# Tensor engine schedule in the expert loop: placing the spread of the next head's indices and gates among the current head's accumulation matmuls

A Trainium2 kernel in raw Bass, reviewed for correctness before it was run.

## The reference

~~~python
import math
import jax, jax.numpy as jnp
from jax import lax
import numpy as np
D_MODEL = 1024
BATCH = 1
SEQ = 128
DEPTH = 1
DEC_BATCH = 1
DEC_SEQ = 512
PAST_LEN = 128
GRID_W = 64
D_SSM = D_MODEL // 2
SSM_CH = 16
N_SSM_GROUPS = D_SSM // SSM_CH
SSM_STATE = 64
D_CONV = D_MODEL // 2
CONV_HEADS = 8
CONV_WIDTH = 3
D_MIX = D_SSM + D_CONV
D_IN = D_SSM + 3 * D_CONV
N_MOD = 6
PEER_HEADS = 8
PEER_NKEYS = 128
PEER_TOPK = 16
PEER_DQ = D_MODEL // 4
N_EXPERTS = PEER_NKEYS ** 2
TOKEN_BLOCK = 128
EPS = 1e-6
kernel_name = "hybrid_s5_shortconv_peer_diffusion_step"
def rmsnorm(x, g):
    xf = x.astype(jnp.float32)
    y = xf * lax.rsqrt(jnp.mean(xf * xf, axis=-1, keepdims=True) + EPS)
    return (y * g.astype(jnp.float32)).astype(x.dtype)
def _combine(left, right):
    a1, b1 = left
    a2, b2 = right
    return a1 * a2, a2 * b1 + b2
def s5_scan(u, h0, lam_re, lam_im, log_dt, b_re, b_im, c_re, c_im, reverse):
    f32 = jnp.float32
    lam = lax.complex(lam_re.astype(f32), lam_im.astype(f32))
    dt = jnp.exp(log_dt.astype(f32))[:, None]
    a_bar = jnp.exp(lam * dt)
    b_mat = lax.complex(b_re.astype(f32), b_im.astype(f32))
    b_bar = ((a_bar - 1.0) / lam)[..., None] * b_mat
    c_mat = lax.complex(c_re.astype(f32), c_im.astype(f32))
    bu = jnp.einsum("gnp,blgp->blgn", b_bar, u.astype(f32).astype(jnp.complex64))
    a = jnp.broadcast_to(a_bar, bu.shape)
    a_cum, h = lax.associative_scan(_combine, (a, bu), reverse=reverse, axis=1)
    h = h + a_cum * h0[:, None]
    y = jnp.einsum("gpn,blgn->blgp", c_mat, h).real
    h_last = h[:, 0] if reverse else h[:, -1]
    return y, h_last
def ssm_mixer(u, h0_f, h0_b, p):
    bn, seq_len, _ = u.shape
    ug = u.reshape(bn, seq_len, N_SSM_GROUPS, SSM_CH)
    y_f, h_f = s5_scan(ug, h0_f, p["lam_re"][0], p["lam_im"][0], p["log_dt"][0], p["b_re"][0], p["b_im"][0],
                       p["c_re"][0], p["c_im"][0], reverse=False)
    y_b, h_b = s5_scan(ug, h0_b, p["lam_re"][1], p["lam_im"][1], p["log_dt"][1], p["b_re"][1], p["b_im"][1],
                       p["c_re"][1], p["c_im"][1], reverse=True)
    y = (y_f + y_b).reshape(bn, seq_len, D_SSM) + p["d_skip"].astype(jnp.float32) * u.astype(jnp.float32)
    g = jax.nn.gelu(y)
    out = g * jax.nn.sigmoid(g @ p["w_glu"].astype(jnp.float32) + p["b_glu"].astype(jnp.float32))
    return out.astype(u.dtype), h_f, h_b
def short_conv(v, w, b, rows):
    bn, seq_len, ch = v.shape
    width = seq_len // rows
    vg = v.reshape(bn, rows, width, ch)
    vp = jnp.pad(vg, ((0, 0), (0, 0), (CONV_WIDTH // 2, CONV_WIDTH // 2), (0, 0)))
    y = sum(w[k] * vp[:, :, k:k + width] for k in range(CONV_WIDTH)) + b
    return y.reshape(bn, seq_len, ch)
def token_mixer(h, h0_f, h0_b, rows, p):
    bn, seq_len, _ = h.shape
    z = h @ p["w_in"]
    u, cb, cc, ch = jnp.split(z, [D_SSM, D_SSM + D_CONV, D_SSM + 2 * D_CONV], axis=-1)
    y_ssm, h_f, h_b = ssm_mixer(u, h0_f, h0_b, p)
    y_conv = cb * short_conv(cc * ch, p["conv_w"], p["conv_b"], rows)
    g = p["out_norm_g"]
    y_ssm = rmsnorm(y_ssm, g[:D_SSM])
    hd = D_CONV // CONV_HEADS
    y_conv = rmsnorm(y_conv.reshape(bn, seq_len, CONV_HEADS, hd), g[D_SSM:].reshape(CONV_HEADS, hd))
    y = jnp.concatenate([y_ssm, y_conv.reshape(bn, seq_len, D_CONV)], axis=-1)
    return y @ p["w_out"], h_f, h_b
def peer(h, w_query, sub_keys, expert_u, expert_v):
    bn, seq_len, d = h.shape
    xs = h.reshape(-1, TOKEN_BLOCK, d)
    sk = sub_keys.astype(jnp.float32)
    def block(xb):
        q = (xb @ w_query).astype(jnp.float32).reshape(TOKEN_BLOCK, PEER_HEADS, 2, PEER_DQ // 2)
        s = jnp.einsum("thse,sne->thsn", q, sk)
        s1, i1 = lax.top_k(s[:, :, 0], PEER_TOPK)
        s2, i2 = lax.top_k(s[:, :, 1], PEER_TOPK)
        cand = (s1[..., :, None] + s2[..., None, :]).reshape(TOKEN_BLOCK, PEER_HEADS, PEER_TOPK * PEER_TOPK)
        cidx = (i1[..., :, None] * PEER_NKEYS + i2[..., None, :]).reshape(TOKEN_BLOCK, PEER_HEADS, PEER_TOPK * PEER_TOPK)
        top, pos = lax.top_k(cand, PEER_TOPK)
        idx = jnp.take_along_axis(cidx, pos, axis=-1)
        gate = jax.nn.softmax(top, axis=-1)
        hid = jnp.einsum("thkd,td->thk", expert_u[idx], xb).astype(jnp.float32)
        act = (jax.nn.gelu(hid) * gate).astype(xb.dtype)
        return jnp.einsum("thk,thkd->td", act, expert_v[idx])
    return lax.map(block, xs).reshape(bn, seq_len, d)
def modulation(cond, w_mod, b_mod):
    m = jax.nn.silu(cond.astype(jnp.float32)) @ w_mod.astype(jnp.float32) + b_mod.astype(jnp.float32)
    return jnp.split(m, N_MOD, axis=-1)
def layer(x, cond, h0_f, h0_b, rows, p):
    sh1, sc1, g1, sh2, sc2, g2 = [m.astype(x.dtype) for m in modulation(cond, p["w_mod"], p["b_mod"])]
    h = rmsnorm(x, p["norm1_g"]) * (1 + sc1) + sh1
    y, h_f, h_b = token_mixer(h, h0_f, h0_b, rows, p)
    x = x + g1 * y
    h = rmsnorm(x, p["norm2_g"]) * (1 + sc2) + sh2
    x = x + g2 * peer(h, p["w_query"], p["sub_keys"], p["expert_u"], p["expert_v"])
    return x, h_f, h_b
def setup_inputs(seed: int = 0) -> dict:
    key = jax.random.key(seed)
    ks = jax.random.split(key, 32)
    f32 = jnp.float32
    def nrm(k, shape, scale):
        return scale * jax.random.normal(k, shape, f32)
    g_shape = (DEPTH, 2, N_SSM_GROUPS, SSM_STATE)
    n_idx = jnp.arange(SSM_STATE, dtype=f32)
    return {
        "x_prompt": nrm(ks[0], (BATCH, SEQ, D_MODEL), 1.0),
        "x_sample": nrm(ks[1], (DEC_BATCH, DEC_SEQ, D_MODEL), 1.0),
        "state_ssm_re": nrm(ks[2], (DEC_BATCH, DEPTH, 2, N_SSM_GROUPS, SSM_STATE), 0.1),
        "state_ssm_im": nrm(ks[3], (DEC_BATCH, DEPTH, 2, N_SSM_GROUPS, SSM_STATE), 0.1),
        "c": nrm(ks[4], (DEC_BATCH, D_MODEL), 1.0),
        "c_ctx": nrm(ks[5], (D_MODEL,), 1.0),
        "w_mod": nrm(ks[6], (DEPTH, D_MODEL, N_MOD * D_MODEL), 0.5 * D_MODEL ** -0.5),
        "b_mod": nrm(ks[7], (DEPTH, N_MOD * D_MODEL), 0.02),
        "norm1_g": 1.0 + nrm(ks[8], (DEPTH, D_MODEL), 0.05),
        "norm2_g": 1.0 + nrm(ks[9], (DEPTH, D_MODEL), 0.05),
        "w_in": nrm(ks[10], (DEPTH, D_MODEL, D_IN), D_MODEL ** -0.5),
        "lam_re": -0.5 + nrm(ks[11], g_shape, 0.01),
        "lam_im": math.pi * n_idx + nrm(ks[12], g_shape, 0.01),
        "log_dt": jax.random.uniform(ks[13], (DEPTH, 2, N_SSM_GROUPS), f32, math.log(1e-3), math.log(1e-1)),
        "b_re": nrm(ks[14], (DEPTH, 2, N_SSM_GROUPS, SSM_STATE, SSM_CH), (2 * SSM_CH) ** -0.5),
        "b_im": nrm(ks[15], (DEPTH, 2, N_SSM_GROUPS, SSM_STATE, SSM_CH), (2 * SSM_CH) ** -0.5),
        "c_re": nrm(ks[16], (DEPTH, 2, N_SSM_GROUPS, SSM_CH, SSM_STATE), (2 * SSM_STATE) ** -0.5),
        "c_im": nrm(ks[17], (DEPTH, 2, N_SSM_GROUPS, SSM_CH, SSM_STATE), (2 * SSM_STATE) ** -0.5),
        "d_skip": nrm(ks[18], (DEPTH, D_SSM), 1.0),
        "w_glu": nrm(ks[19], (DEPTH, D_SSM, D_SSM), D_SSM ** -0.5),
        "b_glu": nrm(ks[20], (DEPTH, D_SSM), 0.02),
        "conv_w": nrm(ks[21], (DEPTH, CONV_WIDTH, D_CONV), 0.5),
        "conv_b": nrm(ks[22], (DEPTH, D_CONV), 0.02),
        "out_norm_g": 1.0 + nrm(ks[23], (DEPTH, D_MIX), 0.05),
        "w_out": nrm(ks[24], (DEPTH, D_MIX, D_MODEL), D_MIX ** -0.5),
        "w_query": nrm(ks[25], (DEPTH, D_MODEL, PEER_HEADS * PEER_DQ), D_MODEL ** -0.5),
        "sub_keys": nrm(ks[26], (DEPTH, 2, PEER_NKEYS, PEER_DQ // 2), (PEER_DQ // 2) ** -0.5),
        "expert_u": nrm(ks[27], (DEPTH, N_EXPERTS, D_MODEL), D_MODEL ** -0.5),
        "expert_v": nrm(ks[28], (DEPTH, N_EXPERTS, D_MODEL), 0.5),
        "final_norm_g": 1.0 + nrm(ks[29], (D_MODEL,), 0.05),
    }
def reference(x_prompt, x_sample, state_ssm_re, state_ssm_im, c, c_ctx, w_mod, b_mod, norm1_g, norm2_g, w_in,
              lam_re, lam_im, log_dt, b_re, b_im, c_re, c_im, d_skip, w_glu, b_glu, conv_w, conv_b,
              out_norm_g, w_out, w_query, sub_keys, expert_u, expert_v, final_norm_g):
    f32 = jnp.float32
    rows = x_sample.shape[1] // GRID_W
    xp, xs = x_prompt, x_sample
    zero_state = jnp.zeros((x_prompt.shape[0], N_SSM_GROUPS, SSM_STATE), jnp.complex64)
    ctx_states = []
    for l in range(DEPTH):
        p = {
            "w_mod": w_mod[l], "b_mod": b_mod[l], "norm1_g": norm1_g[l], "norm2_g": norm2_g[l],
            "w_in": w_in[l], "lam_re": lam_re[l], "lam_im": lam_im[l], "log_dt": log_dt[l],
            "b_re": b_re[l], "b_im": b_im[l], "c_re": c_re[l], "c_im": c_im[l], "d_skip": d_skip[l],
            "w_glu": w_glu[l], "b_glu": b_glu[l], "conv_w": conv_w[l], "conv_b": conv_b[l],
            "out_norm_g": out_norm_g[l], "w_out": w_out[l], "w_query": w_query[l], "sub_keys": sub_keys[l],
            "expert_u": expert_u[l], "expert_v": expert_v[l],
        }
        xp, h_f, h_b = layer(xp, c_ctx[None, None, :], zero_state, zero_state, 1, p)
        ctx_states.append(jnp.stack([h_f, h_b], axis=1))
        h0_f = lax.complex(state_ssm_re[:, l, 0].astype(f32), state_ssm_im[:, l, 0].astype(f32))
        h0_b = lax.complex(state_ssm_re[:, l, 1].astype(f32), state_ssm_im[:, l, 1].astype(f32))
        xs, _, _ = layer(xs, c[:, None, :], h0_f, h0_b, rows, p)
    new_state = jnp.stack(ctx_states, axis=1)
    y_prompt = rmsnorm(xp, final_norm_g)
    y_sample = rmsnorm(xs, final_norm_g)
    return (y_prompt, y_sample, new_state.real, new_state.imag)
_drawn_inputs = setup_inputs
def setup_inputs(seed=0):
    import zlib
    import numpy as np
    out = dict(_drawn_inputs(seed))
    spreads = {}
    factors = {'state_ssm_re': 4.747,
     'state_ssm_im': 4.78,
     'norm2_g': 2.813,
     'lam_re': 4.541,
     'c_re': 2.743,
     'c_im': 2.801,
     'b_glu': 8.0,
     'conv_b': 7.373,
     'out_norm_g': 3.147}
    for name, (base, spread) in spreads.items():
        noise = np.random.default_rng([zlib.crc32(name.encode()), seed]).standard_normal(out[name].shape)
        drawn = base * np.exp(spread * noise) if base else spread * noise
        out[name] = __import__('jax').numpy.asarray(drawn.astype(out[name].dtype))
    for name, factor in factors.items():
        out[name] = (out[name] * factor).astype(out[name].dtype)
    return out
~~~

## The kernel before

This version deadlocked:

~~~text
DeadlockException: Deadlock detected!
simulate(): machine quiescent with 49 timeline(s) still parked — deadlock:
  core 0 I-11618: parked on SemWait { wait: SyncWait { sync_type: semaphore, id: 179, ant_name: Some("topk_done"), wait_mode: sem_ge_imm, wait_value: Some(2), wait_reg: None }, receive_overhead_ns: 8 }
  core 0 I-14942: parked on DeviceAcquire { device: Engine { engine: DVE, component: WAIT_STAGE }, role: OTHER, parts: DeviceParts { mask: 65535, mode: 0 } }
  core 0 I-14943: parked on DeviceAcquire { device: Engine { engine: DVE, component: WAIT_STAGE }, role: OTHER, parts: DeviceParts { mask: 65535, mode: 0 } }
  core 0 I-152: parked on SemWait { wait: SyncWait { sync_type: semaphore, id: 194, ant_name: Some("out_ready"), wait_mode: sem_ge_imm, wait_value: Some(1), wait_reg: None }, receive_overhead_ns: 0 }
  core 0 I-1656: parked on DeviceAcquire { device: Engine { engine: PE, component: WAIT_STAGE }, role: OTHER, parts: DeviceParts { mask: 65535, mode: 0 } }
  core 0 I-1656: parked on SemWait { wait: SyncWait { sync_type: semaphore, id: 186, ant_name: Some("wgt_ready"), wait_mode: sem_ge_imm, wait_value: Some(3), wait_reg: None }, receive_overhead_ns: 29 }
  core 0 I-1657: parked on DeviceAcquire { device: Engine { engine: PE, component: WAIT_STAGE }, role: OTHER, parts: DeviceParts { mask: 65535, mode: 0 } }
  core 0 I-1658: parked on DeviceAcquire { device: Engine { engine: PE, component: WAIT_STAGE }, role: OTHER, parts: DeviceParts { mask: 65535, mode: 0 } }
[cut]
~~~

Parts that the change does not touch are left out, as marked.

~~~python
from contextlib import ExitStack
import concourse.bass as bass
from concourse import mybir
F32 = mybir.dt.float32
U32 = mybir.dt.uint32
I32 = mybir.dt.int32
ALU = mybir.AluOpType
ACT = mybir.ActivationFunctionType
AX = mybir.AxisListType
P = 128
D = 1024
KD = D // P
CTX = 128
LAT = 512
T = CTX + LAT
NBLK = T // P
ROW_W = 64
DS = D // 2
DC = D // 2
KS = DS // P
GC = 16
NG = DS // GC
NPAIR = NG // 2
NS = 64
Q = 8
NCC = CTX // Q
NCL = LAT // Q
NCH = NCC + NCL
NQ = 2 * NPAIR
NLAG = 2 * Q - 1
NMOD = 6
NMT = NMOD * KD
MCH = 2
HEADS = 8
TOPK = 16
NKEY = 128
DQ = 256
SLOTS = 8
TG = 32
NTG = P // TG
EPS = 1e-6
NEG = -3.0e38
TWO_PI = 6.283185307179586
PI_IN = 3.1415925
# ... lines 45 to 47 left out
COL_BMOD = 0
COL_N1 = COL_BMOD + NMT
COL_N2 = COL_N1 + KD
COL_NF = COL_N2 + KD
COL_BGLU = COL_NF + KD
COL_CW = COL_BGLU + KS
COL_CB = COL_CW + 3 * KS
COL_OG = COL_CB + KS
NCOL = COL_OG + KD
# ... lines 57 to 66 left out
def build(nc, xT, condT, cols, w_mod, w_u, w_tiles, w_o, ssm, bc, dskip, skT, w_query, table, y_out, st_out, kfull):
    ctx = ExitStack()
    with ctx:
        def sb(name, shape, dt=F32):
            return ctx.enter_context(nc.sbuf_tensor(name, shape, dt))
        def sem(name):
            return ctx.enter_context(nc.semaphore(name))
        bank = [ctx.enter_context(nc.psum_tensor(f"bank{i}", [P, 512], F32)) for i in range(8)]
# ... lines 75 to 80 left out
        Y = hT_r[0:NCH, 0:Q * DS].rearrange("p (t c) -> p t c", t=Q)
# ... lines 82 to 84 left out
        BP = [r[:, 0:4096].rearrange("p (r q s c) -> p r q s c", r=2, q=NPAIR, s=Q) for r in (x_r, mix_r)]
# ... lines 86 to 91 left out
        BPT = r1[:, 0:8192].rearrange("p (q r n) -> p q r n", q=NQ, r=2)
        CP = r1[:, 8192:17408].rearrange("p (r q j c) -> p r q j c", r=2, q=NQ, j=Q + 1)
        M = r1[:, 0:4096].rearrange("p (g x) -> p g x", g=NG)
# ... lines 95 to 99 left out
        U = r2[:, 4096:4096 + NG * NCH].rearrange("p (g c) -> p g c", g=NG)
        HH = r2[:, 8192:8192 + NCH * 64].rearrange("p (c r d q) -> p c r d q", c=NCH, r=2, d=2)
# ... lines 102 to 147 left out
        AR = sb("AR", [P, 2, NQ])
        AI = sb("AI", [P, 2, NQ])
# ... lines 150 to 253 left out
        NM_BODY = NM2 // KS
        assert NM2 % KS == 0 and NM_BODY == 4
        MOD_AT = [None, 0, 2]
        NCONV = 3 * KS
        CP_POOL = 20
# ... lines 259 to 262 left out
        NORM_AT = [1, 3, 5, 6]
        TOPK_AT = 4
        ACC = [(0, 1), (6, 7)]
        NALL = NBLK * HEADS
        @block.sync
        def _(sp):
            w_mod_v = w_mod.rearrange("(k p) m -> p k m", p=P)
            CW = MCH * P
# ... lines 271 to 291 left out
            for i in range(KS):
                for r in range(3):
                    n = 3 * i + r
                    chunk = NM1 + i * NM_BODY + 2 * r
                    if r and chunk < NMT // MCH:
                        mod_load(chunk)
                        mod_load(chunk + 1)
# ... lines 299 to 323 left out
        def _(pe):
# ... lines 325 to 370 left out
            for s in range(0, Q, 2):
                if s >= 4:
                    pe.wait_ge(u_ev, s - 2)
                for k in range(KD):
                    if s == 0:
                        pe.wait_ge(h_ready, k + 1)
                    if s == 2 and k < KD // 2:
                        turn_input(2 * k)
                        turn_input(2 * k + 1)
                    if s == 4:
                        turn_input(8 + k)
                    for e in range(2):
                        last = mm(bank[(s + e + 2) % 4][0:NCH, :], hT[:, k, s + e:T:Q], wu[:, k, :], start=(k == 0), stop=(k == KD - 1))
                        if k == KD - 1:
                            last.then_inc(u_mm, 1)
            pe.wait_ge(u_ev, Q)
            for g4 in range(NG // 4):
                if g4 >= 2:
                    pe.wait_ge(ut_ev, g4 - 1)
                for j in range(4):
                    g = 4 * g4 + j
                    last = nc.tensor.transpose(bank[2 + g4 % 2][:, j * NCH:(j + 1) * NCH], uc[:, g, :, :].rearrange("p s c -> p (s c)"), ident[0:NCH, 0:NCH])
                last.then_inc(ut_mm, 1)
            pe.wait_ge(ut_ev, NG // 4)
            pe.wait_ge(bpt_ev, 16)
            for g in range(16):
                if g >= 2:
                    pe.wait_ge(s_ev, g - 1)
                for j in range(2):
                    q = 2 * g + j
                    for r in range(2):
                        for a in range(2):
                            last = mm(bank[4 + g % 2][64 * a:64 * a + 64, (2 * j + r) * NCH:(2 * j + r + 1) * NCH],
                                      BPT[:, q, r, 64 * a:64 * a + 64], U[:, 2 * (q % NPAIR) + a, :], start=True, stop=True)
                last.then_inc(s_mm, 1)
            pe.wait_ge(bb_ready, 2)
            pe.wait_ge(cp_ready, 2)
            for g in range(8):
                d = g // 4
                if g >= 2:
                    pe.wait_ge(k_ev, g - 1)
                for j in range(4):
                    q = d * NPAIR + (g % 4) * 4 + j
                    for r in range(2):
                        last = mm(bank[2 + g % 2][0:2 * GC, j * P:(j + 1) * P], Bd[:, r, q, :],
                                  CP[:, r, q, d:d + Q, :].rearrange("p j c -> p (j c)"), start=(r == 0), stop=(r == 1))
                last.then_inc(k_mm, 1)
            def tile(w, kt, src, b0, b1):
                for k in range(kt):
                    mm(bank[b0][:, :], w[:, k, :], src[:, k, CTX:T], start=(k == 0), stop=(k == kt - 1))
                for k in range(kt):
                    last = mm(bank[b1][:, 0:CTX], w[:, k, :], src[:, k, 0:CTX], start=(k == 0), stop=(k == kt - 1))
                last.then_inc(z_mm, 1)
            pe.wait_ge(k_ev, 8)
            pe.wait_ge(s_ev, 16)
            with nc.tensor.Fori(0, KS // 2) as i2:
                for e in range(2):
                    i = i2 * 2 + e
                    for r in range(3):
                        j = MOD_AT[r]
                        if j is not None:
                            mod_pair(i * (NM_BODY // 2) + (NM1 // 2 + j // 2), i * NM_BODY + (NM1 + j))
                        pe.wait_ge((cc_ev, ch_ev, cb_ev)[r], i + 1)
                        n = 3 * e + r
                        pe.wait_ge(wt_in[n % 2], i2 * 48 + (n // 2 + 1) * 16)
                        tile(wt[:, n % 2, :, :], KD, hT, r, 3 + r)
                        if j is not None:
                            for a in range(2):
                                mod_turn(i * NM_BODY + (NM1 + j + a), a)
            pe.wait_ge(ld_m, 16 * Q)
            pe.wait_ge(hb_ready, 2)
            pe.wait_ge(cc_ev, KS + 1)
            pe.wait_ge(ch_ev, KS + 1)
            pe.wait_ge(mod_free, NMT // MCH + 2)
            for g4 in range(NG // 4):
                if g4 >= 2:
                    pe.wait_ge(y_ev, g4 - 1)
                a = g4 % 2
                for j in range(4):
                    pr = 4 * (g4 // 2) + j
                    g = 2 * pr + a
                    out = bank[g4 % 2][0:NCH, j * P:(j + 1) * P]
                    mm(out, U[:, g, :], M[:, g, :], start=True, stop=False)
                    rows_a = slice(64 * a, 64 * a + 64)
                    for r in range(2):
                        mm(out, HH[rows_a, :, r, 0, pr], CP[rows_a, r, pr, 1:Q + 1, :].rearrange("p j c -> p (j c)"),
                           start=False, stop=False)
                        last = mm(out, Hb[rows_a, :, r, pr], CP[rows_a, r, NPAIR + pr, 0:Q, :].rearrange("p j c -> p (j c)"),
                                  start=False, stop=(r == 1))
                last.then_inc(y_mm, 1)
                if g4 in NORM_AT:
                    m = NORM_AT.index(g4)
                    if m >= 1:
                        pe.wait_ge(rms_act, 2 * (RT_CONV + m))
                    add_squares(SQ_CONV + m, 0, 1, headones, sq, 6, 7)
            pe.wait_ge(cb_ev, KS + 1)
            for n in range(2 * KS):
                cb_, th = n // 2, n % 2
                pe.wait_ge(y_gelu, cb_ + 1)
                if n >= 2:
                    pe.wait_ge(gt_ev, n - 1)
                for j in range(4):
                    last = nc.tensor.transpose(bank[2 + n % 2][:, j * NCH:(j + 1) * NCH],
                                               Y[:, 4 * th + j, cb_ * P:(cb_ + 1) * P], ident[0:NCH, 0:NCH])
                last.then_inc(gt_mm, 1)
            pe.wait_ge(gt_ev, 2 * KS)
            for m in range(KS):
                if m >= 2:
                    pe.wait_ge(glu_sig, 2 * (m - 1))
                pe.wait_ge(wt_in[m // 2], (NCONV // 2 + 1) * 16)
                tile(wt[:, m // 2, (m % 2) * KS:(m % 2 + 1) * KS, :], KS, gT, m % 2, 2 + m % 2)
            for m in range(KS):
                add_squares(SQ_SSM, m, KS, ones, sq2, 4, 5)
            def out_part(m, first, ks):
                for k in ks:
                    mm(bank[m % 2][:, :], wo[:, m, k, :], mix[:, k, CTX:T], start=first and k == ks[0], stop=not first and k == ks[-1])
                for k in ks:
                    last = mm(bank[2 + m % 2][:, 0:CTX], wo[:, m, k, :], mix[:, k, 0:CTX],
                              start=first and k == ks[0], stop=not first and k == ks[-1])
                return last
            conv_half, ssm_half = range(KS, KD), range(KS)
            pe.wait_ge(ld_wo, 32)
            pe.wait_ge(mix_ready, KS)
            pe.wait_ge(glu_sig, 2 * KS)
            out_part(0, True, conv_half)
            out_part(1, True, conv_half)
            pe.wait_ge(mix_ready, KD)
            for m in range(KD):
                if m >= 2:
                    pe.wait_ge(x1_ready, 2 * (m - 1))
                    out_part(m, True, conv_half)
                out_part(m, False, ssm_half).then_inc(z_mm, 1)
                if m >= 1:
                    add_squares(SQ_2, m - 1, KD, ones, sq2, 4, 5)
            add_squares(SQ_2, KD - 1, KD, ones, sq2, 4, 5)
            def query(t):
                blk, col0 = t // HEADS, (t % HEADS) * DQ
                if t:
                    pe.wait_ge(sc_ev, t)
                for h in range(2):
                    for k in range(KD):
                        if t == 0 and h == 0:
                            pe.wait_ge(h_ready, KD + k + 1)
                        last = mm(bank[2][:, h * P:(h + 1) * P], wq[:, k, col0 + h * P:col0 + (h + 1) * P], hT[:, k, blk * P:(blk + 1) * P],
                                  start=(k == 0), stop=(k == KD - 1))
                last.then_inc(q_mm, 1)
            def scores(t):
                pe.wait_ge(q_ev, t + 1)
                for h in range(2):
                    last = mm(bank[2][:, DQ + h * P:DQ + (h + 1) * P], qT[:, h, :], sk[:, h, :], start=True, stop=True)
                last.then_inc(sc_mm, 1)
            def spread_experts(t):
                pe.wait_ge(gi_ready, t + 1)
                for s in range(4):
                    for tg in range(NTG):
                        last = mm(bank[3][TG * s:TG * s + TG, 8 * tg:8 * tg + 8], ident[:, TG * tg:TG * tg + TG], gi[:, :, 4 * s:4 * s + 4],
                                  start=True, stop=True)
                last.then_inc(gi_mm, 1)
            def add_rows(G, g):
                pe.wait_ge(wgt_ready, 4 * G + g + 1)
                for h in range(2):
                    for tg in range(NTG):
                        s = (4 * g + tg) % SLOTS
                        last = mm(bank[ACC[G // HEADS % 2][h]][TG * tg:TG * tg + TG, :], wgt[:, g % 2, tg, :],
                                  rows[:, s, D + h * 512:D + (h + 1) * 512],
                                  start=(G % HEADS == 0 and g == 0), stop=(G % HEADS == HEADS - 1 and g == 3))
                        if h:
                            last.then_inc(v_done, 1)
            def turn_hidden(b):
                if b >= 2:
                    pe.wait_ge(x2_ready, b - 1)
                for tg in range(NTG):
                    pe.wait_ge(h2c_ready, NTG * b + tg)
                    for k in range(KD):
                        t0 = b * P + tg * TG
                        for s in range(4):
                            last = mm(bank[4 + k // 4][TG * s:TG * s + TG, (k % 4) * P:(k % 4 + 1) * P], hT[:, k, t0:t0 + TG], ident[:, :],
                                      start=True, stop=True)
                    last.then_inc(h2c_mm, 1)
            def turn_sums(b):
                pe.wait_ge(peer_ev, b + 1)
                pe.wait_ge(h2c_ready, NTG * min(b + 2, NBLK))
                for k in range(KD):
                    last = nc.tensor.transpose(bank[4 + k // 4][:, (k % 4) * P:(k % 4 + 1) * P], peer[:, k * P:(k + 1) * P], ident[:, :])
                last.then_inc(pt_mm, 1)
            def final_squares(b):
                pe.wait_ge(fsq_ready, b + 1)
                pe.wait_ge(topk_done, min(b * HEADS + HEADS + 2, NALL))
                for k in range(KD):
                    last = mm(bank[3][:, DQ:DQ + P], ones[:, :], peer[:, k * P:(k + 1) * P], start=(k == 0), stop=(k == KD - 1))
                last.then_inc(fs_mm, 1)
            pe.wait_ge(ld_wq, 16 * KD)
            pe.wait_ge(ld_sk, 16)
            pe.wait_ge(x1_ready, 2 * KD)
            query(0)
            scores(0)
            pe.wait_ge(h_ready, 3 * KD)
            turn_hidden(0)
            spread_experts(0)
            for G in range(NALL):
                b, head = G // HEADS, G % HEADS
                t = G + 1
                if t < NALL:
                    query(t)
                    scores(t)
                for g in range(4):
                    if g == 0 and head == 0 and b >= 2:
                        pe.wait_ge(peer_ev, b - 1)
                    if g == 3 and head == HEADS - 1 and b < NBLK - 1:
                        turn_hidden(b + 1)
                    if g == 3 and t < NALL:
                        spread_experts(t)
                    add_rows(G, g)
                    if head == 0 and b and g == 1:
                        turn_sums(b - 1)
                    if head == 1 and b and g == 0:
                        final_squares(b - 1)
            turn_sums(NBLK - 1)
            final_squares(NBLK - 1)
        @block.scalar
        def _(act):
            A = nc.scalar.activation
            link = Chain(act, act_seq)
            act.wait_ge(ld_cond, 32)
            A(cond[:, :, :], cond[:, :, :], ACT.Silu).then_inc(silu_done, 1)
            act.wait_ge(ld_ssm, 32)
            A(sv[:, 0, :], ssmv[:, 2, :], ACT.Exp).then_inc(ssm_act, 1)
            act.wait_ge(ssm_dve, 1)
            A(sv[:, 3, :], sv[:, 1, :], ACT.Exp).then_inc(ssm_act, 1)
            act.wait_ge(ssm_dve, 2)
            A(sv[:, 6, :], sv[:, 4, :], ACT.Sin).then_inc(ssm_act, 1)
            A(sv[:, 7, :], sv[:, 5, :], ACT.Sin).then_inc(ssm_act, 1)
            act.sem_inc(mod_free, 2)
            act.sem_inc(cc_ev, 1)
            act.sem_inc(ch_ev, 1)
            act.sem_inc(cb_ev, 1)
            def mod_rows(chunk, a):
                act.wait_ge(mod_mm, chunk + 1)
                row = slice(32 * a, 32 * a + 2)
                A(modrow[row, :], bank[6 + a][row, 0:MCH * P], ACT.Copy).then_inc(mod_row, 1)
            def mod_take(chunk, a):
                act.wait_ge(mod_tr, chunk + 1)
                for m in range(MCH):
                    at = chunk * MCH + m
                    last = A(modT[:, bass.ds(at, 1), :].rearrange("p a c -> p (a c)"), bank[6 + a][:, MCH * P + 2 * m:MCH * P + 2 * m + 2],
                             ACT.Identity, bias=colv[:, bass.ds(at + COL_BMOD, 1)])
                last.then_inc(mod_free, 1)
            def mod_head(i):
                for a in range(2):
                    mod_rows(2 * i + a, a)
                for a in range(2):
                    mod_take(2 * i + a, a)
            def take_input(g):
                act.wait_ge(bpt_mm, g + 1)
                A(BPT[:, 2 * g:2 * g + 2, :, :].rearrange("p q r n -> p (q r n)"), bank[4 + g % 2][:, :], ACT.Copy).then_inc(bpt_ev, 1)
            def square(src, place, s):
                if place >= 2:
                    act.wait_ge(sq_used, place - 1)
                A(s[place % 2], src, ACT.Square).then_inc(sq_ready, 1)
            def roots(used, o, b0, b1, width, xs):
                act.wait_ge(sq_used, used)
                if xs:
                    act.wait_ge(xs_ready, xs)
                A(o[:, 0:CTX], bank[b1][:, 0:CTX], ACT.Sqrt, scale=1.0 / width, bias=eps_c[:, 0:1]).then_inc(rms_act, 1)
                A(o[:, CTX:T], bank[b0][:, :], ACT.Sqrt, scale=1.0 / width, bias=eps_c[:, 0:1]).then_inc(rms_act, 1)
            def modulate(shift, k, c, lo, hi):
                return A(hT[:, k, lo:hi], hT[:, k, lo:hi], ACT.Identity, scale=gs[:, k, c:c + 1],
                         bias=modT[:, shift * KD + k, c:c + 1])
            mod_head(0)
            act.wait_ge(consts, 1)
            act.wait_ge(ld_x, 16)
            for k in range(KD):
                square(hT[:, k, :], k, sq)
            roots(KD, rs, 4, 5, D, 0)
            for i in range(1, NM1 // 2):
                mod_head(i)
            act.wait_ge(mod_ready, 1)
            for k in range(KD):
                act.wait_ge(xs_ready, k + 1)
                modulate(0, k, 0, 0, CTX)
                modulate(0, k, 1, CTX, T).then_inc(h_ready, 1)
            def take_u(s):
                act.wait_ge(u_mm, s + 1)
                A(uc[:, :, s, :], bank[(s + 2) % 4][0:NCH, :].rearrange("p (g c) -> p g c", g=NG), ACT.Copy).then_inc(u_ev, 1)
            for g in range(8):
                take_input(g)
            act.wait_ge(bpt_mm, 8)
            for s in range(4):
                take_u(s)
            for g in range(8, 16):
                take_input(g)
            for s in range(4, Q):
                take_u(s)
            for g4 in range(NG // 4):
                act.wait_ge(ut_mm, g4 + 1)
                A(U[:, 4 * g4:4 * g4 + 4, :].rearrange("p g c -> p (g c)"), bank[2 + g4 % 2][:, 0:4 * NCH], ACT.Copy).then_inc(ut_ev, 1)
            act.wait_ge(cp_ready, 2)
            act.wait_ge(bp_ready, 2)
            for g in range(16):
                d, pr = g // 8, (g % 8) * 2
                act.wait_ge(s_mm, g + 1)
                for r in range(2):
                    src = bank[4 + g % 2][:, 0:4 * NCH].rearrange("p (q r c) -> p c r q", q=2, r=2)[:, :, r, :]
                    if d == 0:
                        last = A(HH[:, 1:NCH, r, 0, pr:pr + 2], src[:, 0:NCH - 1, :], ACT.Copy)
                    else:
                        A(HH[:, NCC:0:-1, r, 1, pr:pr + 2], src[:, 0:NCC, :], ACT.Copy)
                        last = A(HH[:, NCH - 1:NCC:-1, r, 1, pr:pr + 2], src[:, NCC + 1:NCH, :], ACT.Copy)
                last.then_inc(s_ev, 1)
            act.wait_ge(k_out, 16)
            act.wait_ge(s_mm, 16)
            kv = kfull.rearrange("(g p) x -> p g x", p=GC)
            for s in range(Q):
                lag0 = (Q - 1 - s) * GC
                nc.scalar.dma_start(M[s * GC:(s + 1) * GC, :, :], kv[:, :, lag0:lag0 + P]).then_inc(ld_m, 16)
            with nc.scalar.Fori(0, KS) as i:
                act.wait_ge(z_mm, i * 3 + 1)
                act.wait_ge(ch_ev, i + 1)
                A(cc_t[:, CTX:T], bank[0][:, :], ACT.Copy)
                A(cc_t[:, 0:CTX], bank[3][:, 0:CTX], ACT.Copy).then_inc(cc_ev, 1)
                for j in MOD_AT:
                    if j is not None:
                        for a in range(2):
                            mod_rows(i * NM_BODY + (NM1 + j + a), a)
                        for a in range(2):
                            mod_take(i * NM_BODY + (NM1 + j + a), a)
            act.wait_ge(scan_seq, 1)
            A(Hb[:, 0:NCC, :, :], HH[:, NCC - 1::-1, :, 1, :], ACT.Copy).then_inc(hb_ready, 1)
            A(Hb[:, NCC:NCH, :, :], HH[:, NCH - 1:NCC - 1:-1, :, 1, :], ACT.Copy).then_inc(hb_ready, 1)
            act.wait_ge(cb_ev, KS + 1)
            for m in range(KS):
                square(mix[:, KS + m, :], SQ_CONV + m, sq)
                roots(SQ_CONV + m + 1, rs, 6, 7, DC // 8, XS_CONV + m)
            for m in range(KS):
                act.wait_ge(y_ev, 2 * m + 2)
                ym = Y[:, :, m * P:(m + 1) * P]
                A(ym, ym, ACT.Gelu_apprx_tanh).then_inc(y_gelu, 1)
            for n in range(2 * KS):
                act.wait_ge(gt_mm, n + 1)
                cb_, th = n // 2, n % 2
                A(gT[:, cb_, :].rearrange("p (c t) -> p t c", t=Q)[:, 4 * th:4 * th + 4, :],
                  bank[2 + n % 2][:, 0:4 * NCH].rearrange("p (t c) -> p t c", t=4), ACT.Copy).then_inc(gt_ev, 1)
            for m in range(KS):
                act.wait_ge(z_mm, NCONV + m + 1)
                A(mix[:, m, CTX:T], bank[m % 2][:, :], ACT.Sigmoid, bias=col(COL_BGLU + m)).then_inc(glu_sig, 1)
                A(mix[:, m, 0:CTX], bank[2 + m % 2][:, 0:CTX], ACT.Sigmoid, bias=col(COL_BGLU + m)).then_inc(glu_sig, 1)
            act.wait_ge(y_mm, NG // 4)
            for m in range(KS):
                act.wait_ge(glu_ev, m + 1)
                square(mix[:, m, :], SQ_SSM + m, sq2)
            roots(SQ_SSM + KS, rs2, 4, 5, DS, 0)
            for k in range(KD):
                act.wait_ge(x1_ready, 2 * k + 2)
                square(xt[:, k, :], SQ_2 + k, sq2)
            roots(SQ_2 + KD, rs2, 4, 5, D, XS_SSM + 1)
            act.wait_ge(mod_ready, 2)
            act.wait_ge(xs_ready, XS_2 + 1)
            for k in range(KD):
                modulate(3, k, 0, 0, CTX).then_inc(h_ready, 1)
            def take_q(t):
                act.wait_ge(q_mm, t + 1)
                A(qT.rearrange("p h t -> p (h t)"), bank[2][:, 0:DQ], ACT.Copy).then_inc(q_ev, 1)
            def take_scores(t):
                act.wait_ge(sc_mm, t + 1)
                if t:
                    act.wait_ge(cand_ready, t)
                A(sc.rearrange("p h t -> p (h t)"), bank[2][:, DQ:2 * DQ], ACT.Copy).then_inc(sc_ev, 1)
            def exps(t):
                act.wait_ge(cand_ready, t + 1)
                A(e16, top, ACT.Exp, bias=small[:, 0:1], accum_out=small[:, 1:2]).then_inc(exp_done, 1)
            def gelu(G, par, g):
                act.wait_ge(dot_done, G * TOPK + 4 * g + 4)
                A(gel[:, par, 4 * g:4 * g + 4], hid[:, par, 4 * g:4 * g + 4], ACT.Gelu_apprx_tanh).then_inc(gelu_done, 1)
            def take_hidden(b, tg):
                act.wait_ge(h2c_mm, NTG * b + tg + 1)
                if b:
                    act.wait_ge(dot_done, (b * HEADS - 1) * TOPK + 12 + tg + 1)
                A(h2r[tg][:, 0:512], bank[4][:, :], ACT.Copy)
                A(h2r[tg][:, 512:1024], bank[5][:, :], ACT.Copy).then_inc(h2c_ready, 1)
            def take_sums(b):
                act.wait_ge(v_done, (b + 1) * HEADS * TOPK + SLOTS)
                if b:
                    act.wait_ge(out_dma, b * 16)
                A(peer[:, 0:512], bank[ACC[b % 2][0]][:, :], ACT.Copy)
                A(peer[:, 512:1024], bank[ACC[b % 2][1]][:, :], ACT.Copy).then_inc(peer_ev, 1)
            def final_square(b):
                act.wait_ge(x2_ready, b + 1)
                A(peer.rearrange("p (k t) -> p k t", k=KD), xt[:, :, b * P:(b + 1) * P], ACT.Square).then_inc(fsq_ready, 1)
            def final_root(b):
                act.wait_ge(fs_mm, b + 1)
                A(frs[:, :], bank[3][:, DQ:DQ + P], ACT.Sqrt, scale=1.0 / D, bias=eps_c[:, 0:1]).then_inc(frt, 1)
            take_q(0)
            take_scores(0)
            for k in range(KD):
                act.wait_ge(xs_ready, XS_2 + 1 + k + 1)
                modulate(3, k, 1, CTX, T).then_inc(h_ready, 1)
            exps(0)
            for tg in range(NTG):
                take_hidden(0, tg)
            for G in range(NALL):
                b, head = G // HEADS, G % HEADS
                e, t = G % 2, G + 1
                more = t < NALL
                if more:
                    take_q(t)
                    take_scores(t)
                for g in range(4):
                    if g == 1 and more:
                        exps(t)
                    if g == 3 and head == HEADS - 1 and b < NBLK - 1:
                        for tg in range(NTG - 1):
                            take_hidden(b + 1, tg)
                    gelu(G, e, g)
                    if g == 3 and head == HEADS - 1 and b < NBLK - 1:
                        take_hidden(b + 1, NTG - 1)
                    if head == 0 and b and g == 0:
                        take_sums(b - 1)
                    if head == 1 and b:
                        if g == 0:
                            final_square(b - 1)
# ... lines 791 to 796 left out
        def _(dve):
            V = nc.vector
# ... lines 799 to 873 left out
            for q4 in range(CP_POOL, NQ, 4):
                q = slice(q4, q4 + 4)
                J = Q + 1
# ... lines 877 to 905 left out
            STEP = 12
# ... lines 907 to 965 left out
            NT = 25
# ... lines 967 to 1006 left out
            def dot(G, par, k):
                s, tg = k % SLOTS, k % NTG
                if G % HEADS == 0 and k < NTG:
                    dve.wait_ge(h2c_ready, G // HEADS * NTG + tg + 1)
                dve.wait_ge(row_in[s], G * 32 + (k // SLOTS + 1) * 16)
# ... lines 1012 to 1045 left out
            assert cl.n == NT, cl.n
            for G in range(NALL):
                b, head = G // HEADS, G % HEADS
                e, t = G % 2, G + 1
                cl = Chain(dve, topk_seq, t * NT)
                for k in range(TOPK):
                    if t < NALL:
                        if TOPK_AT <= k < TOPK_AT + 5:
                            topk_stage(cl, t, 1 - e, k - TOPK_AT)
# ... lines 1055 to 1058 left out
                    dot(G, e, k)
                    if k % 4 == 1 and G * 4 + k // 4:
                        weigh(*((G, e, k // 4 - 1) if k > 4 else (G - 1, 1 - e, 3)))
                    if head == 0 and b and k == 11:
                        final_add(b - 1)
                    if head == 1 and b and k == 13:
                        final_norm(b - 1)
            weigh(NALL - 1, 1, 3)
            final_add(NBLK - 1)
            final_norm(NBLK - 1)
        @block.gpsimd
        def _(pool):
            G_ = nc.gpsimd
# ... lines 1072 to 1083 left out
            for q4 in range(0, CP_POOL, 4):
                q = slice(q4, q4 + 4)
                w = P9 if q4 < NPAIR else P9r
                J = Q + 1
# ... lines 1088 to 1090 left out
                T_ = G_.tensor_tensor
# ... lines 1092 to 1119 left out
            pool.sem_inc(v_done, SLOTS)
            for G in range(NALL):
                e = G % 2
                pool.wait_ge(topk_done, G + 1)
# ... lines 1124 to 1163 left out
def kernel(**inputs):
# ... lines 1165 to 1169 left out
    args = [nc.dram_tensor(n, a.shape, mybir.dt.from_np(a.dtype), kind="ExternalInput").ap() for n, a in arrays.items()]
    args.append(nc.dram_tensor("y_out", (P, KD, T), F32, kind="ExternalOutput").ap())
    args.append(nc.dram_tensor("st_out", (P, 2, NQ), F32, kind="ExternalOutput").ap())
    args.append(nc.dram_tensor("kfull", (DS, NLAG * GC), F32, kind="Internal").ap())
# ... lines 1174 to 1180 left out
~~~

## The change

The expert loop is software-pipelined: while head `G` computes its dots and weighted row sums, the top-k of head `t = G + 1` is computed, spread over partitions by small identity matmuls into bank 3, and handed to the gather queue. The change issues `spread_experts(t)` one accumulation group earlier on the tensor engine, before `add_rows(G, 2)` instead of before `add_rows(G, 3)`. The vector engine can then collect the spread values before it produces the third group of weights, so the two engines no longer wait on each other and the next gathers can start sooner.

~~~diff
--- before.py
+++ after.py
@@ -577,9 +577,9 @@
                     if g == 0 and head == 0 and b >= 2:
                         pe.wait_ge(peer_ev, b - 1)
                     if g == 3 and head == HEADS - 1 and b < NBLK - 1:
                         turn_hidden(b + 1)
-                    if g == 3 and t < NALL:
+                    if g == 2 and t < NALL:
                         spread_experts(t)
                     add_rows(G, g)
                     if head == 0 and b and g == 1:
                         turn_sums(b - 1)
~~~

## The check

The check is the build for the chip, then a run in the instruction-level simulator with its race detector on. The run must end, and the outputs must be finite and agree with the reference within bounds. The ways it can end:

A. it passes
B. a data race: two accesses to the same memory (SBUF, PSUM or DRAM) that nothing orders, a PSUM bank conflict among them
C. a semaphore race: a wait that different increments can meet, or an increment or clear that is not ordered with a wait and can change what the wait sees
D. deadlock or hang: instructions wait on each other for ever, whether the build finds the cycle, the simulator stops, or the run times out
E. NaN or inf turns up in an output or on the way
F. wrong values: finite, but they differ from the reference by more than the check allows
G. a read of memory that was never written or still holds another tile's data, or an access out of bounds
H. the build refuses the kernel: no space, an operand or instruction that the hardware rules do not allow, or a check of the builder such as low-precision accumulation
I. the chip stops the program with an error

## The review, before the run

**The old cycle.** PE was parked on `wgt_ready >= 3`, which is `add_rows(0, 2)`. That increment comes from `weigh(0, 0, 2)` at DVE `k == 13`. Pool was parked on `topk_done >= 2`. `wgt_ready >= 2` had already been met, so DVE was past `k == 9`. The likely blocker is therefore a DVE wait for `gi_mm >= 2` somewhere in `k` 10 to 13, in lines not shown. PE would have issued that spread only after `add_rows(0, 2)`.

**The new order.** PE runs `add_rows(G,1)` (needs `4G+2`, DVE `k == 9`), then `spread_experts(t)`, then `add_rows(G,2)`.
- `gi_ready` needs the top-k stages (`k` 4 to 8) and `exps(t)`. ACT runs `exps(t)` after `gelu(G,e,0)` and before `gelu(G,e,1)`, so neither needs `add_rows(G,2)`.
- Rows 12 to 15 of `G` need only slots released by `add_rows(G,1)`.
- The cycle is open for every `G`.

**Block boundaries.**
- Head 0: `turn_sums(b-1)` stands after group 1 and before the spread. It needs `peer_ev` (ACT, after `gelu` 0) and `h2c_ready`, which the previous trip completes. `final_add` at `k == 11` can proceed.
- Head 7: the spread now precedes `turn_hidden(b+1)`. The latter uses banks 4 and 5 and waits on dots 12 to 14, so there is no new cycle.
- Head 1: `final_squares` waits for `topk_done >= 8b+2`, reached in trip `8b`. Safe.

**Counts.** There is still one `gi_mm` per `t`, 40 in all. `wgt_ready` and `v_done` counts do not change.

**Data.**
- `gi` and columns 0:32 of bank 3: `gi_ready` for `t` follows DVE's collection of `t-1` in DVE order. Safe.
- Gate and index buffers appear to be doubled by parity (`1 - e`, `e = G % 2`).
- Shapes, start flags and numerics do not change. All spread matmuls are single-shot, and PE order keeps them apart from the `final_squares` accumulation group.

**The least trusted place: bank 3 in head 1 of blocks 1 to 4.** `final_squares(b-1)` writes `bank[3][:, DQ:DQ+P]`. ACT's `final_root(b-1)` reads it: `A(frs[:, :], bank[3][:, DQ:DQ + P], ACT.Sqrt, ...)`. The next spread, `t = 8b+2`, writes columns 0:32 of the same bank on all partitions. The Trainium skill's PSUM page says that two engines in one bank and quadrant collide even at disjoint columns, and that bank access must be guarded by semaphore. The code follows this elsewhere: `query` waits on `sc_ev`, and `final_squares` waits on `topk_done`, though its columns differ from those DVE reads.

`spread_experts` waits only on `gi_ready`, never on `frt`. Any order after `final_root` would have to come from its position.
- `final_square` runs after `gelu(G,e,0)`, and its root is in the hidden lines. It cannot follow `gelu` 3, because `final_norm` at `k == 13` needs it. So it most likely follows `gelu` 1, or else `gelu` 2.
- At the old place, `add_rows(G,2)` needed `wgt_ready 4G+3`, hence `gelu(G,e,2)`, which follows a root placed at `g == 1`.
- At the new place, PE has seen only `wgt_ready 4G+2`, hence `gelu(G,e,1)`, which precedes the root.
- `gi_ready` adds only `exps(t)`, which is earlier still. DVE waits for `frt` in `final_norm` at `k == 13`, after the `gi_mm` wait.

With b = 1, G = 9, t = 10: nothing visible orders ACT's read of bank 3 before PE's write of spread 10, nor before DVE's read of it. Real timing probably separates them, since `add_rows(9,1)` takes several microseconds. If the detector judges by ordering per bank, it objects. If it judges by bytes or actual overlap, the run passes. The old run stopped at G = 0 and never reached this point.

Chances: A 0.41, B 0.44, C 0.02, D 0.08, E 0.01, F 0.02, G 0.01, H 0.005, I 0.005.

Forecast: B

## The result

The version failed with a data race.

~~~text
PsumBankConflict: PSUM bank conflict (core 0): Activation READ(bank3) and the earlier PE WRITE(bank3) both use PSUM bank 3, partitions 0-31, and nothing orders them: the earlier instruction is PE instruction #2122 and engine Activation is only synchronized with PE instructions through #2110. Two engines may not access one 2048-byte PSUM bank within the same 32-partition quadrant at the same time, reads included and whether or not their bytes overlap (here partitions 0-31 on PE and 0-127 on Activation): the bank is one single-ported RAM per partition and the hardware does not arbitrate. On trn2 the NEFF runs to completion and NRT reports TRAINIUM_NC_ERROR_TYPE_PSUM_COLLISION (NRT_EXEC_COMPLETED_WITH_ERR, code 1004), a colliding read can return corrupted data and a colliding Activation or DVE write is mostly dropped; measured for every pairing of a PE write, an Activation read or write and a DVE read or write in one block, clean across quadrants and across banks. Order the two with a semaphore wait, or put them on different banks. (neuron-cc's scheduler fences such pairs, in a pass concourse does not run; Tile serializes the accesses to each PSUM bank.)
Prior Instruction I-2468 :  PE Matmult out=[dt.float32@bank3_set+24:[[512, 32], [1, 8]]] in=[dt.float32@mix_r_set+5056:[[5120, 128], [16, 2], [1, 4]], dt.float32@ident_set+96:[[128, 128], [1, 32]]] start_tensor_calc=True stop_tensor_calc=True tile_size=(128, 32) tile_position=(0, 0) 
Current Instruction I-5841 : ACT Activation wait:S[fs_mm]>=1 out=[dt.float32@frs_set:[[128, 128], [1, 128]]] in=[dt.float32@bank3_set+256:[[512, 128], [1, 128]], dt.float32@eps_c_set:[[1, 128], [1, 1]], 0.0009765625, 0] func=ActivationFunctionType.Sqrt  update:S[frt]++1
~~~

## The repair

A later version passed the same check. Against the failing version:

~~~diff
--- before.py
+++ after.py
@@ -532,38 +532,37 @@
                     for tg in range(NTG):
                         s = (4 * g + tg) % SLOTS
                         last = mm(bank[ACC[G // HEADS % 2][h]][TG * tg:TG * tg + TG, :], wgt[:, g % 2, tg, :],
                                   rows[:, s, D + h * 512:D + (h + 1) * 512],
                                   start=(G % HEADS == 0 and g == 0), stop=(G % HEADS == HEADS - 1 and g == 3))
                         if h:
                             last.then_inc(v_done, 1)
             def turn_hidden(b):
                 if b >= 2:
-                    pe.wait_ge(x2_ready, b - 1)
+                    pe.wait_ge(frt, b - 1)
                 for tg in range(NTG):
                     pe.wait_ge(h2c_ready, NTG * b + tg)
                     for k in range(KD):
                         t0 = b * P + tg * TG
                         for s in range(4):
                             last = mm(bank[4 + k // 4][TG * s:TG * s + TG, (k % 4) * P:(k % 4 + 1) * P], hT[:, k, t0:t0 + TG], ident[:, :],
                                       start=True, stop=True)
                     last.then_inc(h2c_mm, 1)
             def turn_sums(b):
                 pe.wait_ge(peer_ev, b + 1)
                 pe.wait_ge(h2c_ready, NTG * min(b + 2, NBLK))
                 for k in range(KD):
                     last = nc.tensor.transpose(bank[4 + k // 4][:, (k % 4) * P:(k % 4 + 1) * P], peer[:, k * P:(k + 1) * P], ident[:, :])
                 last.then_inc(pt_mm, 1)
             def final_squares(b):
                 pe.wait_ge(fsq_ready, b + 1)
-                pe.wait_ge(topk_done, min(b * HEADS + HEADS + 2, NALL))
                 for k in range(KD):
-                    last = mm(bank[3][:, DQ:DQ + P], ones[:, :], peer[:, k * P:(k + 1) * P], start=(k == 0), stop=(k == KD - 1))
+                    last = mm(bank[4][:, 0:P], ones[:, :], peer[:, k * P:(k + 1) * P], start=(k == 0), stop=(k == KD - 1))
                 last.then_inc(fs_mm, 1)
             pe.wait_ge(ld_wq, 16 * KD)
             pe.wait_ge(ld_sk, 16)
             pe.wait_ge(x1_ready, 2 * KD)
             query(0)
             scores(0)
             pe.wait_ge(h_ready, 3 * KD)
             turn_hidden(0)
             spread_experts(0)
@@ -752,19 +751,19 @@
                 if b:
                     act.wait_ge(out_dma, b * 16)
                 A(peer[:, 0:512], bank[ACC[b % 2][0]][:, :], ACT.Copy)
                 A(peer[:, 512:1024], bank[ACC[b % 2][1]][:, :], ACT.Copy).then_inc(peer_ev, 1)
             def final_square(b):
                 act.wait_ge(x2_ready, b + 1)
                 A(peer.rearrange("p (k t) -> p k t", k=KD), xt[:, :, b * P:(b + 1) * P], ACT.Square).then_inc(fsq_ready, 1)
             def final_root(b):
                 act.wait_ge(fs_mm, b + 1)
-                A(frs[:, :], bank[3][:, DQ:DQ + P], ACT.Sqrt, scale=1.0 / D, bias=eps_c[:, 0:1]).then_inc(frt, 1)
+                A(frs[:, :], bank[4][:, 0:P], ACT.Sqrt, scale=1.0 / D, bias=eps_c[:, 0:1]).then_inc(frt, 1)
             take_q(0)
             take_scores(0)
             for k in range(KD):
                 act.wait_ge(xs_ready, XS_2 + 1 + k + 1)
                 modulate(3, k, 1, CTX, T).then_inc(h_ready, 1)
             exps(0)
             for tg in range(NTG):
                 take_hidden(0, tg)
             for G in range(NALL):
~~~

## Which parts matter

Each of these was run through the same check:

- only the part of the repair at lines 541 to 541 (from `pe.wait_ge(x2_ready, b - 1)`) of the failing version: failed with a data race, as before
- only the part of the repair at lines 558 to 560 (from `pe.wait_ge(topk_done, min(b * HEADS + HEADS + 2, NALL))`) of the failing version: read memory that it had not written, or went out of bounds ("RuntimeError: Attempt to read data for psum tensor bank3 (id: 4) accessed memory that's partially uninitialized")
- the repair without its part at lines 541 to 541 (from `pe.wait_ge(x2_ready, b - 1)`) of the failing version: passed the check
- the repair without its part at lines 761 to 761 (from `A(frs[:, :], bank[3][:, DQ:DQ + P], ACT.Sqrt, scale=1.0 / D, bias=eps_`) of the failing version: read memory that it had not written, or went out of bounds ("RuntimeError: Attempt to read data for psum tensor bank3 (id: 4) accessed memory that's partially uninitialized")

## Why

**The fault.** `final_squares(b - 1)` leaves its sums in `bank[3][:, DQ:DQ + P]`. ACT's `final_root` reads them there with `A(frs[:, :], bank[3][:, DQ:DQ + P], ACT.Sqrt, ...)`. `spread_experts(t)` writes columns 0 to 31 of the same bank, and its only wait is `pe.wait_ge(gi_ready, t + 1)`. It never waits for `frt`, the increment that ends the root.

**How the message comes about.** The ACT instruction waits for `fs_mm >= 1`, so it is `final_root(0)`. PE issues `final_squares(0)` in trip G = 9 (b = 1, head 1), after `add_rows(9, 0)`. With the new `if g == 2 and t < NALL:`, PE then runs `add_rows(9, 1)` and `spread_experts(10)`.

The PE instruction writes `bank3+24` from partition 0 and reads `ident+96`. That gives `8 * tg` = 24 and `TG * s` = 0, so tg = 3, s = 0: the fourth matmul of a spread. The numbers fit trip 9. If #2110 is the matmul that increments `fs_mm`, the eight matmuls of `add_rows(9, 1)` are #2111 to #2118, and the fourth spread matmul is #2122. ACT's knowledge of PE would thus end at `fs_mm`, before the spread's writes. The columns are disjoint, but the rule goes by bank and quadrant.

**The repair.** The sums move to `bank[4][:, 0:P]` in `final_squares`, and `final_root` reads them there. These two lines belong together.
- Writer moved without the reader (only lines 558 to 560, or the repair without line 761): the root still reads bank 3 and fails on partially uninitialised memory.
- Both moved, without line 541: the check passes.

This is a cure. The root no longer shares a bank with the spread or with DVE's collection of it. In bank 4 the order can be followed. `final_squares` waits for `fsq_ready`, which ACT gives only after `x2_ready`; that DVE has then finished with the `turn_sums` results is inferred from left-out lines. The next PE write to bank 4 is `turn_hidden`, in head 7 of the block, for blocks 1 to 3; in block 4 it is `turn_sums(NBLK - 1)` after the loop.

**What is not needed.** Changing `x2_ready` to `frt` in `turn_hidden` names the right condition for bank 4. It failed alone with the race as before, and the repair passes without it. The likely reason is that DVE's later `wgt_ready` increments already follow `final_norm`, whose body is left out.

The deleted wait on `topk_done`, whose increment is in left-out lines, most likely protected bank 3; the repair passes without it. It sits in the same part as the bank move, so moving the bank and keeping the wait is not run.

**Not settled.** The call of `final_root` is in left-out lines. If it follows `gelu` 1, the old placement ordered the spread after it through `wgt_ready 4G+3`, and the change opened the race. If it follows `gelu` 2, the old placement did not order the two either. The old version deadlocked before it reached this place. Whether the two accesses overlapped in simulated time is not shown; the report calls the PE write the earlier one and says that nothing orders them.

## On a chip

Yes, whenever the two accesses coincide. By the PSUM page of the Trainium skill and the tool message, the run would complete with status 1004, and ACT's read could return corrupted data, here the sums from which `frs` is computed. Whether they would coincide in time on a chip is not shown.

## The review in hindsight

The review named the pair, the bank, the trip and the spread: "With b = 1, G = 9, t = 10: nothing visible orders ACT's read of bank 3 before PE's write of spread 10". The deciding step was to compare what PE had seen at the new place, `wgt_ready 4G+2`, with what it had seen at the old one, `4G+3`, and to ask whether either lies after the root. It also applied the rule by bank and did not stop at the disjoint columns. It was right that the old deadlock is gone: the failing run got as far as trip 9, and the repaired version, which keeps the new placement, passed.

One remark has no support: "Real timing probably separates them, since `add_rows(9,1)` takes several microseconds". It assumes that the root reads first and the spread writes later. The tool lists the PE write as the earlier access and the ACT read as the later one. The placement of `final_root` is in left-out lines, so the time between the two could not be known. That guess, together with the doubt whether the detector judges by ordering or by actual overlap, kept 0.41 on a pass, although the missing wait on `frt` was already established.

## What to carry to other kernels

When an instruction moves earlier to break a deadlock, list the waits it used to stand behind and see which other accesses they were ordering. Check every PSUM bank it touches by bank and quadrant, not by column, against every other engine that reads or writes there. If a result is moved to another bank, move its writer and its reader together, and check the new bank's other accesses in the same way: moving only the writer here ended in a read of unwritten memory.
